# A change to a kernel

A Trainium2 kernel in raw Bass. Each change is traced through the code before it is run; then its result is given, and at the end why.

## The inputs

From the reference program:

~~~python
D_MODEL = 1024
BATCH = 1
SEQ = 512
DEPTH = 2
MEM_LEN = 256
EPS = 1e-6
SSM_HEADS = 16
SSM_HEAD_DIM = 64
D_SSM = SSM_HEADS * SSM_HEAD_DIM
SSM_GROUPS = 4
SSM_STATE = 128
SSM_CONV = 4
SSM_CHUNK = 128
CONV_CH = D_SSM + 2 * SSM_GROUPS * SSM_STATE
MLA_HEADS = 16
QK_NOPE = 64
QK_ROPE = 32
V_DIM = 64
Q_LORA = 384
KV_LORA = 256
D_ATTN = MLA_HEADS * V_DIM
ROPE_THETA = 10000.0
Q_BLOCK = 128
D_MIX = D_SSM + D_ATTN
_O1 = D_SSM
_O2 = _O1 + CONV_CH
_O3 = _O2 + SSM_HEADS
_O4 = _O3 + Q_LORA
_O5 = _O4 + KV_LORA
D_IN = _O5 + QK_ROPE
IN_SPLITS = (_O1, _O2, _O3, _O4, _O5)
MEM_HEADS = 4
MEM_HEAD_DIM = D_MODEL // MEM_HEADS
D_FF = 2816
FFN_CONV = 3
CTX_LEN = 256
GRID_W = 64
N_MIXERS = 3
HEAD_DIM = 64
N_HEADS = D_MODEL // HEAD_DIM
N_KV_HEADS = max(1, N_HEADS // 4)
NA_WIN_H = 8
NA_WIN_W = 16
NA_QCOLS = 16
NA_KCOLS = NA_QCOLS + NA_WIN_W
SWA_RADIUS = 128
D_FF_2 = ((8 * D_MODEL // 3 + 127) // 128) * 128
CONV_W = 3
RMS_EPS = 1e-6
NEG_INF = -1e30
def setup_inputs(seed=0):
    out = dict(first_inputs(seed))
    for name, value in second_inputs(seed + 1).items():
        if name != "x":
            out[name + "_2"] = value
    return out
def setup_inputs(seed=0):
    import zlib
    import numpy as np
    out = dict(_drawn_inputs(seed))
    spreads = {}
    factors = {'ssm_norm': 3.758,
     'q_norm': 4.401,
     'attn_out_norm': 3.351,
     'norm_mem_q': 8.0,
     'norm_mem_kv': 8.0,
     'norm_ffn': 3.464,
     'ffn_conv_b': 3.363,
     'g_attn_2': 8.0,
     'g_ffn_2': 6.501,
     'na_g_q_2': 8.0,
     'na_g_k_2': 8.0,
     'na_rpb_2': 6.698,
     'swa_g_q_2': 8.0,
     'swa_g_k_2': 8.0,
     'swa_sink_2': 8.0,
     'ffn_conv_b_2': 6.983}
    for name, (base, spread) in spreads.items():
        noise = np.random.default_rng([zlib.crc32(name.encode()), seed]).standard_normal(out[name].shape)
        drawn = base * np.exp(spread * noise) if base else spread * noise
        out[name] = jnp.asarray(drawn.astype(out[name].dtype))
    for name, factor in factors.items():
        out[name] = (out[name] * factor).astype(out[name].dtype)
    return out
~~~

## The kernel

This version passes the check below. Parts that the changes do not touch are left out, as marked.

~~~python
from contextlib import ExitStack
import numpy as np
import concourse.bass as bass
from concourse import mybir
F32 = mybir.dt.float32
F32R = mybir.dt.float32r
I32 = mybir.dt.int32
ALU = mybir.AluOpType
ACT = mybir.ActivationFunctionType
AX = mybir.AxisListType
P = 128
SEQ, CTX, DM = 512, 256, 1024
LAYERS = 2
KD = DM // P
QB = SEQ // P
EPS = 1e-6
SSM_HEADS, SSM_DIM, GROUPS, STATE = 16, 64, 4, 128
PER_GROUP = SSM_HEADS // GROUPS
# ... lines 19 to 21 left out
QL, KVL = 384 // P, 256 // P
MLA_HEADS, PAIRS = 16, 8
MEM = 256
MEM_HEADS = 4
FF = 2816 // P
FTAPS = 3
HEADS, HD, KV_HEADS = 16, 64, 4
# ... lines 29 to 59 left out
class Linear:
    def __init__(self, key, tile0, split0, chunk0, n_m, n_k):
        self.tile0, self.split0, self.chunk0, self.n_m, self.n_k = tile0, split0, chunk0, n_m, abs(n_k)
        self.split = key[0] not in WHOLE
        self.per_m = -(-n_k // 8) if n_k else 1
        self.tiles = n_m * self.per_m if n_k >= 0 else 2 * self.n_k // 2
        self.done = tile0 + self.tiles
        self.pairs = n_k < 0
        self.used, self.used0 = ("tile_used", split0) if self.split else ("raw_used", tile0)
def place_linears():
    at, tile, split, chunk = {}, 0, 0, 0
# ... lines 71 to 76 left out
        lin.freed = chunk
    return at, tile
def columns():
    at, n = {}, 0
    def add(name, k):
        nonlocal n
        at[name] = n
# ... lines 84 to 100 left out
def build(nc, a_stream, a_x, a_mem, a_ctx, a_pos, a_cols, a_const, a_bias, a_mod, a_out):
    L, n_tiles = place_linears()
    COL, n_cols = columns()
    with ExitStack() as stack:
# ... lines 105 to 110 left out
        def sem(name):
# ... lines 112 to 125 left out
        prob, probT = quarters[:, 0:2, :], quarters[:, 2:4, :]
# ... lines 127 to 138 left out
        sum2 = sb("sum2", [P, 2, 2])
        inv2 = sb("inv2", [P, 2, 2])
# ... lines 141 to 155 left out
        psf = ps[:, :, :].rearrange("p b n -> p (b n)")
        def cut(at, *shape, of=arena):
            n = int(np.prod(shape))
            assert at + n <= ARENA
            v = of[:, at:at + n]
            return v if len(shape) == 1 else v.rearrange(
                "p (" + " ".join("abc"[:len(shape)]) + ") -> p " + " ".join("abc"[:len(shape)]),
                **{k: s for k, s in zip("abc", shape)})
# ... lines 164 to 169 left out
        ident, ones = K("ident"), K("ones")
# ... lines 171 to 181 left out
        ytmp = cut(17920, SEQ)
        tcols = cut(22528, 3, 4 * 16)
# ... lines 184 to 189 left out
        cs_h = [prob[:, 0, 0:512], prob[:, 1, 0:512], probT[:, 0, 0:512], probT[:, 1, 0:512]]
# ... lines 191 to 193 left out
        m_in = cut(14336, KD, MEM)
        m_h, m_rest = cut_parts(16384, KD, MEM), cut_parts(12288, KD, MEM)
        m_q = cut(4096, KD, SEQ)
        m_k = cut(8192, KD, MEM)
        m_v = cut(10240, 2, DM)
        glu = cut(0, FF, SEQ)
# ... lines 200 to 212 left out
        q2 = cut(0, KD, SEQ)
        k2 = cut(4096, KD, SEQ + CTX)
        v2 = cut(10240, 6, DM)
        v2_swa = cut(7168, 6, KV_HEADS * HD)
        qc2 = cut(16384, KD, CTX)
        v2_shifted = nc.alloc_sbuf_tensor_at("v2_shifted", [P, 3, DM], F32, offset=place["rstd"])
        na_prob = [quarters[:, 2 * s:2 * s + 2, :].rearrange("p a b -> p (a b)") for s in range(2)]
        na_probT = [cut(20480 + 1024 * s, 1024) for s in range(2)]
        swa_prob = [cut(8704 + 1024 * s, 1024) for s in range(2)]
        swa_probT = [cut(11264 + 1024 * s, 1024) for s in range(3)]
        bias_of = [t[:, :, :].rearrange("p a b -> p (a b)").rearrange("p (a b k) -> p a b k", a=2, b=QB) for t in (sq, conv)]
        S = {}
        for name in ("mem_in", "pos_in", "cols_in", "const_in", "tables_in", "ctx_in", "stored", "tile_used", "lin_free",
                     "sq_ready", "sq_added", "norm_mm", "mixed", "squared_gain", "final_done", "turned_sum", "spread", "var_ready", "std_ready", "newton", "rstd_ready", "normed", "modded",
                     "conv_base", "conv_tap", "xbc_ready", "silu_ready", "glu_ready",
                     "h_half", "h_ready", "raw_half", "raw_used", "tile_half", "half_ready", "rest_ready", "gh_ready", "g_ready", "ang", "trig", "rope_done", "kpe_mul", "kpe_ready", "q_proj", "q_evac", "k_evac", "v_evac", "o_evac",
                     "mla_inv", "mla_pn", "sc_done", "biased", "max_raw", "nm_ready", "p_done", "ri_ready", "pn_done", "pt_done",
                     "pt_ready", "pv_done", "dt_a", "dt_d", "tcol", "xs_t", "xd_evac", "xd2_ready", "b_t", "b_evac", "cb_done",
                     "cb_evac", "csb_done", "ecs_ready", "t_ready", "e_ready", "m_ready", "st_done", "prev_step",
# ... lines 232 to 238 stand in the diff
        mod_landed = [sem(f"mod_landed{i}") for i in range(MOD_TILES)]
        x_in = [sem(f"x_in{k}") for k in range(KD)]
        def wait(eng, name, value):
            if not isinstance(value, int) or value > 0:
                eng.wait_ge(S[name] if isinstance(name, str) else name, value)
        def repeat(eng, count, body, tail=False, head=1):
            for i in range(head if count > 2 else 1):
# ... lines 246 to 254 left out
        class Norm:
            def __init__(self, n_chunks, width, features, exact=False, bank=4, pooled=False, tail=1, halves=True, turned=None, columns=1, slots=conv):
                self.i = len(norms)
                self.n, self.w, self.features, self.exact, self.bank = n_chunks, width, features, exact, bank
                self.columns, self.slots = columns, slots
                self.squares = 0 if not columns else n_chunks - 1 if pooled else n_chunks
                self.adds = n_chunks if pooled else max(0, n_chunks - tail - 1) if columns else 0
                self.tail = 0 if pooled else tail
                self.sums = 1 + self.tail if columns else 0
                self.halves = halves
                self.turned = turned
                self.turned0 = sum(m.turned is not None for m in norms)
                self.counted = columns < 2
                self.normed0 = sum(m.n * m.counted for m in norms)
                self.half0 = sum(m.n for m in norms if m.halves)
                self.sq0 = sum(m.squares for m in norms)
                self.add0 = sum(m.adds for m in norms)
                self.mm0 = sum(m.sums for m in norms)
                self.exact0 = sum(m.exact for m in norms)
                self.done = self.normed0 + n_chunks
                norms.append(self)
# ... lines 276 to 286 left out
            def ready(self, k):
                return [("normed", self.normed0 + k + 1)]
        class Unscaled:
            def __init__(self, n, gain_of, high, rest):
                self.at, self.scaled, self.gain_of, self.high, self.rest = n * KD, n // 2 * 2, gain_of, high, rest
        def pre_high_act(act, pre, ready, chunks):
            for k in chunks:
                for name, value in ready(k):
                    wait(act, name, value)
                act.activation(pre.high[k], x[:, k, :], ACT.Identity, scale=pre.gain_of(k)).then_inc(S["pre_high"], 1)
        def pre_rest_dve(dve, pre, chunks):
            for k in chunks:
                dve.wait_ge(S["pre_high"], pre.at + k + 1)
                dve.scalar_tensor_tensor(out=pre.rest[k], in0=x[:, k, :], scalar=pre.gain_of(k), in1=pre.high[k].bitcast(F32),
                                         op0=ALU.mult, op1=ALU.subtract).then_inc(S["pre_rest"], 1)
        def pre_scale_dve(dve, pre, lin, nm, to, name):
            dve.tensor_copy(rstd[:, :], nm.rows()).then_inc(S["pre_rows"], 1)
            dve.wait_ge(S["pre_rows"], pre.at // KD + 1)
# ... lines 305 to 307 left out
        def squares_act(act, nm, src, ready, chunks=None, before={}):
# ... lines 309 to 329 left out
        def norm_pe(pe, nm, only=None):
# ... lines 331 to 371 left out
        def inverse_dve(dve, nm, spread=True):
# ... lines 373 to 379 left out
            dve.reciprocal(r, t).then_inc(S["newton" if nm.exact else "rstd_ready"], 1)
# ... lines 381 to 410 left out
        def split_dve(dve, nm, src, gain_of, high, rest, shift=None, moved=None, chunks=None, before=None, inverse=True):
# ... lines 412 to 418 left out
            def leave(k):
                dve.wait_ge(S["half_ready"], nm.half0 + k + 1)
                to, top = rest(k), high(k).bitcast(F32)
                if moved:
                    ins = dve.tensor_tensor(to, moved(k), top, ALU.subtract)
                elif shift:
                    ins = dve.scalar_tensor_tensor(out=to, in0=slot(nm, k), scalar=shift(k), in1=top, op0=ALU.add,
                                                   op1=ALU.subtract)
                else:
                    ins = dve.tensor_tensor(to, slot(nm, k), top, ALU.subtract)
                ins.then_inc(S["rest_ready"], 1)
# ... lines 430 to 437 left out
        def high_act(act, nm, high, shift=None, moved=None, chunks=None):
            for k in chunks or range(nm.n):
                act.wait_ge(S["normed"], nm.normed0 + k + 1)
                to, of_ = high(k), slot(nm, k)
                if moved:
                    wait(act, "rest_ready", nm.half0 + k - 3)
                    act.activation(by_columns(moved(k), False), by_columns(of_, True), ACT.Identity, bias=shift(k))
                    act.activation(by_columns(to, False), by_columns(of_, True), ACT.Identity, bias=shift(k)).then_inc(S["half_ready"], 1)
                elif shift:
                    act.activation(to, of_, ACT.Identity, bias=shift(k)).then_inc(S["half_ready"], 1)
# ... lines 448 to 513 left out
        def highs(act, lin, then={}):
# ... lines 515 to 526 left out
        def twin_pe(pe, lin, nm, rhs, width, m0, after):
            for k in range(KD):
                if k in (0, 4):
                    for m in (m0, m0 + 1):
                        if k == 0:
                            pe.wait_ge(S["raw_half"], lin.split0 + m + 1)
                            if after:
                                wait(pe, "lin_free", after[m])
# ... lines 535 to 550 left out
        def unscaled_pe(pe, lin, pre, between, after):
            for n, (m, k0) in enumerate([(0, 0), (1, 0), (0, 4), (1, 4)]):
                t = (lin.tile0 + m) % 2
                if k0 == 0:
                    pe.wait_ge(S["raw_half"], lin.split0 + m + 1)
                    wait(pe, "lin_free", after[m])
                else:
                    pe.wait_ge(S["raw_used"], lin.tile0 + m + 1)
                for k in range(k0, k0 + 4):
                    block = slice(k * P, (k + 1) * P)
                    pe.wait_ge(S["pre_rest"], pre.at + k + 1)
# ... lines 562 to 565 left out
        def linear_pe(pe, lin, rhs, width, ready=lambda k: (), hook=None, midway=None, after=None, finish=True, head=1, twin=None, pre=None, between={}):
            u = steps(lin)
            if after is None:
                wait(pe, "lin_free", lin.chunk0)
            def chunk(i, j):
                first = isinstance(i, int) and i == 0 and j == 0
                if isinstance(i, int) and i * u + j < u:
                    if after and j in after:
                        wait(pe, "lin_free", after[j])
                else:
                    pe.wait_ge(S["lin_free"], lin.chunk0 + i * u + (j + 1 - u))
# ... lines 577 to 624 left out
        def linear_each(eng, lin, op, half=None, tail=False, head=1, ahead=0):
# ... lines 626 to 646 left out
        def rows_pe(pe, lin, lhs, n_tok, width, ready=lambda k: (), hook={}, after=None, bank=0):
            per = TILE // width
            for t in range(lin.tiles):
                half, t_in = divmod(t, KD // per)
                if t_in == 0 and after is None:
                    wait(pe, "lin_free", lin.chunk0)
                slot_at = (lin.tile0 + t) % 2
                pe.wait_ge(S["raw_half"], lin.split0 + t + 1)
                for kk in range(per):
# ... lines 656 to 658 left out
                    part = slice(kk * width, (kk + 1) * width)
                    for name, value in ready(k) if t < KD // per else ():
                        wait(pe, name, value)
                    for tok in range(n_tok):
                        x_h, x_r = lhs(k, tok)
                        at = bank + half * n_tok + tok
                        if k == 0 and after:
                            wait(pe, "lin_free", after.get(at, lin.chunk0))
# ... lines 667 to 675 left out
        def rows_act(act, lin, n_tok, width, dst, then={}, bank=0):
            per = KD * width // TILE
            for t in range(lin.tiles):
# ... lines 679 to 681 left out
                if t % per == per - 1:
                    act.wait_ge(S["tile_used"], lin.split0 + t + 1)
                    at = bank + t // per * n_tok
                    act.activation(dst(t // per), ps[:, at:at + n_tok, :width], ACT.Copy).then_inc(S["lin_free"], 1)
        class Pass:
            def __init__(self, n, u0, units):
                self.n, self.u0, self.units = n, u0, units
                self.scores, self.turned = (4 * 512, 5 * 512), (6 * 512, 7 * 512)
                self.prob, self.probT = prob, probT
# ... lines 691 to 698 left out
        def heads_of(a):
            return slice(a * HD, (a + 1) * HD)
        def att_pe(pe, A, p, half, par, first, last, fill={}):
# ... lines 702 to 720 left out
            def values(un, u0, n):
# ... lines 722 to 724 left out
                blocks = un["w"] // P
# ... lines 726 to 751 left out
        def att_dve(dve, A, p, half, par, first, last, then={}):
            def top(un, u0, n):
# ... lines 754 to 758 left out
                for i, (lo, hi, add) in enumerate(un["add"]):
                    part = psf[:, A.scores[n % 2] + lo:A.scores[n % 2] + hi]
                    dve.tensor_tensor(part, part, add, ALU.add).then_inc(S["biased"], 1)
# ... lines 762 to 781 left out
        def att_act(act, A, p, half, par, first, last, then={}):
# ... lines 783 to 809 left out
        MLA_UNITS, MEM_UNITS, NA_UNITS, SWA_UNITS = 2 * QB, MEM_HEADS * QB, QB + CTX // P, QB
# ... lines 811 to 816 left out
        B_NA = LAYERS * PAIRS * MLA_UNITS
        B_SWA = B_NA + PAIRS * QB
        INV_NA = LAYERS * MEM_UNITS
        INV_SWA = INV_NA + PAIRS * NA_UNITS
        class MlaUnit:
            def __init__(self, l, p, n):
                self.b, self.a, self.par = n // 2, n % 2, p % 2
                self.u = p * MLA_UNITS + n
                self.at = U_MLA[l] + self.u
                self.head = l * MLA_HEADS + 2 * p + self.a
                self.pair = l * PAIRS + p
                self.w = (self.b + 1) * P
                self.biased = B_MLA[l] + self.u + 1
                self.scores = ps[:, 3 + self.u % 3, 0:self.w]
                self.turned = ps[:, 6 + self.u % 2, 0:self.w]
                self.prob = conv[:, self.u % 4, 0:self.w]
                self.probT = quarters[:, self.u % 4, 0:self.w]
                self.c = slice(self.u % 4, self.u % 4 + 1)
# ... lines 835 to 837 left out
        lat_high, lat_rest = lat_spaces[:QL + KVL], lat_spaces[QL + KVL:]
        mw_space = hc_parts[:, 0:6, :].rearrange("p a b -> p (a b)")
        SECTIONS = [(0, QL * P), (QL * P, 2 * QL * P), (2 * QL * P, (2 * QL + KVL) * P)]
        mw_high = [mw_space[:, 0:QL * P], mw_space[:, 2 * QL * P:3 * QL * P], rstd_parts[:, 0:KVL * P]]
        mw_rest = [mw_space[:, QL * P:2 * QL * P], mw_space[:, 3 * QL * P:4 * QL * P], rstd_parts[:, KVL * P:2 * KVL * P]]
# ... lines 843 to 1071 left out
                pool.tensor_tensor(lat_rest[k], small[:, k, :], lat_high[k].bitcast(F32), ALU.subtract).then_inc(S["lat_rest"], 1)
# ... lines 1073 to 1232 left out
        def ssd_act(act, l):
# ... lines 1234 to 1238 left out
            for g in range(GROUPS):
# ... lines 1240 to 1242 left out
                for r in range(PER_GROUP):
# ... lines 1244 to 1248 left out
                    for c in range(QB):
                        cc = slice(c * P, (c + 1) * P)
                        ins = act.activation(mdec[:, r, cc], ps[:, r, cc], ACT.Relu, bias=tcol(1, c, g * PER_GROUP + r, 1), scale=-1.0)
# ... lines 1252 to 1263 left out
        def ssd_dve(dve, l):
# ... lines 1265 to 1268 left out
            for j in range(KD):
                dve.wait_ge(S["xs_t"], l * KD + j + 1)
                dve.tensor_tensor(xd[:, :, j * P:(j + 1) * P].rearrange("p c (h d) -> p c h d", h=2),
                                  ps[:, j % 2, :].rearrange("p (c h d) -> p c h d", c=QB, h=2),
                                  tcol(0, CC, 2 * j, 2).unsqueeze(3).to_broadcast([P, QB, 2, 64]), ALU.mult).then_inc(S["xd_evac"], 1)
            for g in range(GROUPS):
                dve.wait_ge(S["cb_done"], l * GROUPS + g + 1)
                dve.tensor_tensor(cbm[:, g, :].rearrange("p (c n) -> p c n", c=QB), ps[:, 4 + g % 2, :].rearrange("p (c n) -> p c n", c=QB),
                                  K("lower").unsqueeze(1).to_broadcast([P, QB, P]), ALU.mult).then_inc(S["cb_evac"], 1)
            for g in range(GROUPS):
# ... lines 1279 to 1285 left out
                for c in (1, 2):
                    dve.wait_ge(S["prev_step"], p0 + 2 * c - 1)
                    end = c * P + P - 1
                    dve.tensor_tensor(prevs[:, c, :].rearrange("p (r d) -> p r d", r=4), prevs[:, c - 1, :].rearrange("p (r d) -> p r d", r=4),
                                      ecs[:, :, end:end + 1].to_broadcast([P, 4, 64]), ALU.mult).then_inc(S["prev_step"], 1)
# ... lines 1291 to 1310 left out
        def ssd_pool(pool, l):
            for g in range(GROUPS):
# ... lines 1313 to 1316 left out
                for c in range(QB - 1):
                    ins = pool.tensor_tensor(xd2[:, c, :].rearrange("p (h d) -> p h d", h=4),
                                             xd[:, c, g * 256:(g + 1) * 256].rearrange("p (h d) -> p h d", h=4),
                                             tcol(2, c, 4 * g, 4).unsqueeze(2).to_broadcast([P, 4, 64]), ALU.mult)
                ins.then_inc(S["xd2_ready"], 1)
# ... lines 1322 to 1326 left out
        def xbc_act(act, l):
            def op(i, j, m):
# ... lines 1329 to 1332 left out
                act.wait_ge(S["lin_free"], L["xbc", l].chunk0 + m + 1)
# ... lines 1334 to 1340 left out
        at = 0
# ... lines 1342 to 1349 left out
        def taps_dve(dve, lin, base0, taps0, width, taps, then=None, half=None, head=1):
            inner = len(taps) - 1
            def op(i, j, m):
                dve.wait_ge(S["conv_base"], base0 + m + 1)
                for n, (w, shift) in enumerate(taps):
# ... lines 1355 to 1360 left out
                    dve.scalar_tensor_tensor(out=to, in0=of, scalar=w(m), in1=to, op0=ALU.mult, op1=ALU.add)\
                       .then_inc(S["conv_tap"] if n < inner else S["lin_free"], 1)
# ... lines 1363 to 1366 left out
        def up_act(act, lin, key_w, key_b, base_tap, pair0, width, down, then=None, head=1, pre=None):
            def op(i, j, m):
                if pre and isinstance(i, int) and i == 0 and j < 2:
                    act.wait_ge(S["pre_scaled"], pre.scaled + j + 1)
# ... lines 1371 to 1377 left out
                if j % 2:
                    act.wait_ge(S["lin_free"], lin.chunk0 + m)
# ... lines 1380 to 1388 left out
        def up_pool(pool, lin, pair0, width, down, split=True, then=None, head=1, ahead=0):
            def pair(i, q):
# ... lines 1391 to 1402 left out
                pool.wait_ge(S["lin_free"], lin.chunk0 + i * 4 + (2 * q + 2))
# ... lines 1404 to 1413 left out
        D_AT, at = {}, 0
# ... lines 1415 to 1418 left out
        def down_pe(pe, key, width, ready, hook={}):
            lin = L[key]
            for n in range(lin.tiles):
# ... lines 1422 to 1427 left out
                for m in range(4):
# ... lines 1429 to 1431 left out
                    for kk in range(2):
                        k = 2 * pair + kk
                        if k == 0 and half == 0:
                            wait(pe, "lin_free", lin.chunk0 - 3 + m)
# ... lines 1436 to 1459 left out
        def down_act(act, key, pair0, width, then={}):
# ... lines 1461 to 1467 left out
        def down_dve(dve, key, to, width, gate=None, then={}, split=False):
            lin = L[key]
            def add(half):
                for m in range(4 * half, 4 * half + 4):
                    if gate is None:
                        ins = dve.tensor_tensor(to[:, m, :], to[:, m, :], ps[:, m, :width], ALU.add)
                    else:
                        ins = dve.scalar_tensor_tensor(out=to[:, m, :], in0=ps[:, m, :width], scalar=gate(m), in1=to[:, m, :],
                                                       op0=ALU.mult, op1=ALU.add)
                    ins.then_inc(S["lin_free"], 1)
# ... lines 1478 to 1490 left out
        def down_pool(pool, key, then={}, inputs=None):
# ... lines 1492 to 1500 left out
        def residual_dve(dve, lin, to, width, gate=None, then=None, half=None):
            def op(i, j, m):
                if gate is None:
                    ins = dve.tensor_tensor(to[:, m, :], to[:, m, :], ps[:, j, :width], ALU.add)
                else:
                    ins = dve.scalar_tensor_tensor(out=to[:, m, :], in0=ps[:, j, :width], scalar=gate(m), in1=to[:, m, :],
                                                   op0=ALU.mult, op1=ALU.add)
                ins.then_inc(S["lin_free"], 1)
# ... lines 1509 to 1512 left out
        STEPS = 4 * MOD_TILES
# ... lines 1514 to 1520 left out
        def mod_tile_dve(dve, l, g, j):
            at = group_at(l, g)
            dve.wait_ge(mod_landed[j], at * 16 + 16)
            for kk in range(2):
                for v in range(2):
                    n, k = 4 * j + 2 * kk + v, 2 * j + kk
                    part, last = mod_tile[j][:, kk, :], n >= STEPS - 2
# ... lines 1528 to 1530 left out
                    if n < 2:
                        dve.tensor_scalar(mod_acc[v], part, cond[:, k, v:v + 1], None, ALU.mult).then_inc(S["mod_step"], 1)
# ... lines 1533 to 1589 left out
        def copy_act(act, lin, to, width, func=ACT.Copy, scale=1.0, then={}, skip=0):
            def op(i, j, m):
                if skip and isinstance(m, int) and m < skip:
                    return
                if skip and isinstance(m, int) and m == skip:
                    act.wait_ge(S["lin_free"], lin.chunk0 + skip)
                act.activation(to(m), ps[:, j, :width], func, scale=scale).then_inc(S["lin_free"], 1)
# ... lines 1597 to 1600 left out
        def o_high_act(act, at, evac, value, to, of_):
            act.wait_ge(S[evac], value)
# ... lines 1603 to 1608 left out
        def out_pe(pe, l, hook={}):
            lin = L["out", l]
            wait(pe, "lin_free", lin.chunk0)
            for n in range(lin.tiles):
# ... lines 1613 to 1615 left out
                if m >= 4 and not scan:
                    pe.wait_ge(S["lin_free"], lin.chunk0 + m - 3)
# ... lines 1618 to 1633 left out
        def out_residual_dve(dve, l, to, then={}):
            lin = L["out", l]
            for n in range(lin.tiles):
                m, scan = out_tile(n)
                if scan:
                    dve.wait_ge(S["tile_used"], lin.split0 + n + 1)
                    dve.tensor_tensor(to[:, m, :], to[:, m, :], ps[:, m % 4, :], ALU.add).then_inc(S["lin_free"], 1)
# ... lines 1641 to 1664 left out
        def mem_act(act, l):
            def out(hd):
                act.wait_ge(S["pv_done"], U_MEM[l] + (hd + 1) * QB)
# ... lines 1668 to 1671 left out
        N = []
# ... lines 1673 to 1690 left out
        QK_AT, at = {}, 0
# ... lines 1692 to 1695 left out
        def qk_pe(pe, key, rhs, width, ready=lambda k: (), also=None, after=None, midway=None, finish=True):
            q0 = QK_AT[key]
            def hook(i, j):
# ... lines 1699 to 1702 left out
                pe.matmul(ps[:, 4 + j % 2, :width], K("blocks"), sq[:, j, :width], start=True, stop=True).then_inc(S["qsq_mm"], 1)
                if also:
                    also(m)
            linear_pe(pe, L[key], rhs, width, ready, hook, midway, after, finish)
            return 4, lambda: hook((L[key].n_m - 1) // 4, (L[key].n_m - 1) % 4)
        def qk_act(act, key, width, scaled):
            q0 = QK_AT[key]
            scale, bias = (1.0, "hd_eps") if scaled else (1.0 / HD, "eps")
# ... lines 1711 to 1719 left out
        def qk_dve(dve, key, width, dst, gain_of, then=None, half=None):
            q0 = QK_AT[key]
            def op(i, j, m):
                dve.wait_ge(S["lin_free"], L[key].chunk0 + m)
                dve.wait_ge(S["qstd_ready"], q0 + m + 1)
                dve.reciprocal(rstd[:, :width], root_of[j % 2][:, :width]).then_inc(S["qrstd_ready"], 1)
                dve.wait_ge(S["qrstd_ready"], q0 + m + 1)
                dve.scalar_tensor_tensor(out=dst(m), in0=ps[:, j, :width], scalar=gain_of, in1=rstd[:, :width], op0=ALU.mult,
                                         op1=ALU.mult).then_inc(S["lin_free"], 1)
                if then:
                    then(m)
            linear_each(dve, L[key], op, half)
        def by_columns(v, natural):
            dims = dict(g=GRID_W // STRIPE, r=SEQ // GRID_W, c=STRIPE)
# ... lines 1734 to 1742 stand in the diff
                        self.units.append(Unit(n, block, heads, len(self.units)))
            def block_done(self, n):
                un = self.units[n]
                return un.block if un.heads[-1] == 1 else None
            def scores(self, n):
                un, at = self.units[n], n % 2 * 1024
                return psf[:, at:at + un.step * len(un.heads)].rearrange("p (a k) -> p a k", a=len(un.heads))[:, :, 0:un.w]
            def turned(self, n):
                un = self.units[n]
                return psf[:, TURNED:TURNED + un.step * len(un.heads)].rearrange("p (a k) -> p a k", a=len(un.heads))[:, :, 0:un.w]
            def cut(self, tiles, n):
                un = self.units[n]
                return tiles[n % len(tiles)][:, 0:un.step * len(un.heads)].rearrange("p (a k) -> p a k", a=len(un.heads))[:, :, 0:un.w]
        class Block:
            def __init__(self, p, kv, w, q, k, v, to, view=lambda t: t, add=()):
                self.p, self.kv, self.w, self.q, self.k, self.v, self.to, self.view, self.add = p, kv, w, q, k, v, to, view, add
        class Unit:
            def __init__(self, block, of_, heads, n):
                self.block, self.of, self.heads, self.n, self.w = block, of_, heads, n, of_.w
                self.step = 512 if len(heads) == 2 else 640
                self.c = slice(heads[0], heads[-1] + 1)
        def duo_pe(pe, D):
            def scores(n):
                un = D.units[n]
                wait(pe, "p_done", D.u0 + n - 1)
                for lo, hi, key in un.of.k:
                    for i, a in enumerate(un.heads):
                        for at, end in ((lo, hi),) if hi <= 512 or lo >= 512 else ((lo, 512), (512, hi)):
                            mm = pe.matmul(D.scores(n)[:, i, at:end], un.of.q(heads_of(a)), k2[heads_of(a), un.of.kv, key + at - lo:key + end - lo],
                                           start=True, stop=True)
                mm.then_inc(S["sc_done"], 1)
            def turn(n):
                pe.wait_ge(S["p_done"], D.u0 + n + 1)
# ... lines 1776 to 1781 stand in the diff
            def values(n):
                v = D.block_done(n)
# ... lines 1784 to 1795 stand in the diff
                        pT = D.cut(D.probT, n)[:, a, :] if block.w <= 512 else D.cut(D.probT, n - 1 + a)[:, 0, :]
                        mm = pe.matmul(psf[heads_of(a), VALUES:VALUES + P], block.v(b, a), pT[:, b * P:(b + 1) * P],
                                       start=b == 0, stop=b == block.w // P - 1)
                mm.then_inc(S["pv_done"], 1)
            N = len(D.units)
            for name, value in D.ready:
                wait(pe, name, value)
            scores(0)
            scores(1)
            for name, value in D.turn_ready:
                wait(pe, name, value)
            for n in range(N):
                if n >= 2:
                    values(n - 2)
                if n + 2 < N:
                    scores(n + 2)
                turn(n)
            values(N - 2)
            values(N - 1)
        def duo_exps_act(act, D, n):
            un = D.units[n]
            act.wait_ge(S["nm_ready"], D.u0 + n + 1)
            wait(act, "pt_done", D.u0 + n - 1)
            wait(act, "ri_ready", D.inv0 + un.block - 1)
# ... lines 1820 to 1825 stand in the diff
            if n >= len(D.probT):
# ... lines 1827 to 1833 stand in the diff
            dve.wait_ge(S["pv_done"], D.v0 + v + 1)
            dve.tensor_tensor(block.to, block.view(psf[:, VALUES:VALUES + P]), block.view(inv_row[:, :]), ALU.mult).then_inc(S[D.evac], 1)
        def na_blocks():
            out = []
            for p in range(PAIRS):
                cols_of = lambda a, p=p: slice(p * P + a * HD, p * P + (a + 1) * HD)
                def values(b, cols_of=cols_of):
                    def of_(kb, a):
                        if kb >= 2:
                            return v2[:, QB + kb - 2, cols_of(a)]
                        if b in (0, 3):
                            return v2[:, (0 if b == 0 else 2) + kb, cols_of(a)]
                        return v2_shifted[:, b - 1 + kb, cols_of(a)]
# ... lines 1847 to 1850 left out
                    k = [(0, 512, NA_AT[b])] if NA_AT[b] + NA_KEYS == SEQ else [(0, NA_KEYS, NA_AT[b]), (NA_KEYS, NA_KEYS + CTX, SEQ)]
                    to = by_columns(h[:, p, :], True)[:, :, 2 * b:2 * b + 2, :]
                    lat[b] = Block(p, p, NA_KEYS + CTX, q, k, values(b), to, lambda v: v.rearrange("p (g r c) -> p r g c", g=2, c=STRIPE),
                                   [(0, NA_KEYS, bias_of[p % 2][:, :, b, :])])
                for b in range(CTX // P):
                    q = lambda hs, p=p, b=b: qc2[hs, p, b * P:(b + 1) * P]
                    con.append(Block(p, p, CTX, q, [(0, CTX, SEQ)], lambda kb, a, cols_of=cols_of: v2[:, QB + kb, cols_of(a)],
                                     hc[:, p, b * P:(b + 1) * P]))
# ... lines 1859 to 1879 stand in the diff
            added = [0]
            def top(n):
                un = NA.units[n]
                dve.wait_ge(S["sc_done"], U_NA + n + 1)
                for lo, hi, bias in un.of.add:
                    dve.wait_ge(bias_in[un.of.p % 2], 32 * (un.of.p // 2 + 1))
# ... lines 1886 to 1896 stand in the diff
            N = len(NA.units)
            for n in range(N + 3):
                if n < N:
# ... lines 1900 to 1906 stand in the diff
                    rest_of_pair(p - 1, at == 5)
            rest_of_pair(PAIRS - 1, False)
            rest_of_pair(PAIRS - 1, True)
        def na_act(act):
            def high_of_pair(p, context):
                to, of_ = (oc_high, hc) if context else (o_high, h)
                done = (4, 6) if p else (6, 4)
                o_high_act(act, O_NA + p * 2 + context, "na_evac", p * NA_UNITS + done[context], to[:, p, :], of_[:, p, :])
            N = len(NA.units)
            for n in range(N + 1):
                if n < N:
                    duo_exps_act(act, NA, n)
                if n > 0:
                    duo_copy_act(act, NA, n - 1)
                p, at = divmod(n, NA_UNITS)
                if p and at in (3, 4) and n < N:
                    high_of_pair(p - 1, at == 4)
                if n == N - 3:
# ... lines 1925 to 1932 left out
        def rope2_pe(pe, m):
            pe.wait_ge(S["lin_free"], L["q", 1].chunk0 + m + 1 if m < KD else L["k", 1].chunk0 + m - KD + 1)
# ... lines 1935 to 1965 left out
        SWA = Duo(U_SWA, INV_SWA, swa_blocks(), swa_prob, swa_probT, "swa_evac",
                  [("lin_free", L["vc", 1].freed), ("roped", ROT0)], [])
        SWA.v0 = U_SWA
        def swa_pe(pe):
            duo_pe(pe, SWA)
        def swa_dve(dve):
            added = [0]
            def top(n):
# ... lines 1974 to 1976 left out
                for lo, hi, mask in un.of.add:
                    part = SWA.scores(n)[:, :, lo:hi]
                    dve.tensor_tensor(part, part, mask.unsqueeze(1).to_broadcast([P, len(un.heads), P]), ALU.add).then_inc(S["biased"], 1)
                    added[0] += 1
                dve.wait_ge(S["biased"], B_SWA + added[0])
# ... lines 1982 to 1984 left out
            def inverse(n):
                v = SWA.block_done(n)
                if v is None:
                    return
                dve.wait_ge(S["p_done"], U_SWA + n + 1)
                dve.wait_ge(S["sink_exp"], n + 1)
                dve.tensor_tensor(sum2[:, v % 2, :], sum2[:, v % 2, :], esink[:, v % 2, :], ALU.add).then_inc(S["sum_ready"], 1)
                dve.wait_ge(S["sum_ready"], v + 1)
                dve.reciprocal(inv2[:, v % 2, :], sum2[:, v % 2, :]).then_inc(S["ri_ready"], 1)
# ... lines 1994 to 1999 left out
            N, per = len(SWA.units), len(SWA.units) // PAIRS
# ... lines 2001 to 2010 left out
        def swa_act(act):
            def high_of_pair(p):
                o_high_act(act, O_SWA + p, "swa_evac", (p + 1) * SWA_UNITS, o_high[:, p, :], h[:, p, :])
            N, per = len(SWA.units), len(SWA.units) // PAIRS
            for n in range(N + 1):
                if n < N:
                    un = SWA.units[n]
                    duo_exps_act(act, SWA, n)
                    for a in un.heads:
                        ins = act.activation(esink[:, un.block % 2, a:a + 1], cols[:, COL["sink"] + 2 * un.of.p + a:COL["sink"] + 2 * un.of.p + a + 1],
                                             ACT.Exp, bias=top2[:, un.block % 2, a:a + 1])
                    ins.then_inc(S["sink_exp"], 1)
# ... lines 2023 to 2043 left out
        def freed(lin):
# ... lines 2045 to 2084 left out
        block = stack.enter_context(nc.Block())
# ... lines 2086 to 2101 left out
        def _(pe):
            pe.wait_ge(S["const_in"], 16)
            for l in range(LAYERS):
# ... lines 2105 to 2111 left out
                else:
                    def mix_sums():
                        pe.wait_ge(S["lin_free"], L["down", l - 1].freed)
# ... lines 2115 to 2128 left out
                pe.wait_ge(S["lin_free"], L["mq", l].freed)
# ... lines 2130 to 2134 left out
                if l == LAYERS - 1:
                    def context():
                        pe.wait_ge(S["lin_free"], L["down", l].chunk0 + 4)
# ... lines 2138 to 2143 left out
            for l in range(LAYERS):
# ... lines 2145 to 2167 left out
                else:
# ... lines 2169 to 2171 left out
                    def context_sums():
                        pe.wait_ge(S["lin_free"], L["downc", 0].freed)
# ... lines 2174 to 2187 left out
        def _(dve):
# ... lines 2189 to 2237 left out
            dve.tensor_scalar(nsink[:, :], cols[:, COL["sink"]:COL["sink"] + HEADS], -1.0, None, ALU.mult).then_inc(S["nsink_ready"], 1)
# ... lines 2239 to 2278 left out
        def _(act):
# ... lines 2280 to 2283 left out
            act.dma_start(posi[:, :], a_pos.to_broadcast([P, SEQ])).then_inc(S["pos_in"], 16)
# ... lines 2285 to 2506 left out
    half, rot = ROPE // 2, np.r_[ROPE // 2:ROPE, 0:ROPE // 2]
# ... lines 2508 to 2514 left out
        for at in (64, 96):
# ... lines 2516 to 2562 left out
    at, n = columns()
# ... lines 2564 to 2607 left out
    half = HD // 2
# ... lines 2609 to 2656 left out
~~~

## The check

Each version is built for the chip and then run in the instruction-level simulator with its race detector on. The run must end, and the outputs must be finite and agree with the reference within bounds. A version can fail by a data race, a semaphore race, a deadlock, NaN or inf, wrong values, a read of memory that it has not written, or a refusal by the build. The simulator fills memory that was never written with NaN and refuses most reads of bytes that still belong to an earlier tile.

## Change 1, to the kernel above

~~~diff
--- before.py
+++ after.py
@@ -232,7 +232,7 @@
                      "cs_ready", "y_done", "y_evac", "yz_ready", "cond_ready", "mod_step", "mod_summed",
                      "mod_ready", "gain_ready", "qsq_ready", "qsq_mm", "qstd_ready", "qrstd_ready", "rot_mm",
                      "rot_cos", "rot_sin", "roped", "shifted", "inv_spread", "inv_row", "sink_exp", "sum_ready", "mo_evac", "na_evac", "swa_evac", "o_high", "o_rest", "mo_high",
-                     "k_proj", "lat_high", "lat_rest", "mw_high", "mw_rest", "pre_high", "pre_rest", "pre_rows", "pre_scaled", "nsink_ready"):
+                     "k_proj", "lat_high", "lat_rest", "mw_high", "mw_rest", "pre_high", "pre_rest", "pre_rows", "pre_scaled", "p_half", "ri_half", "divided", "nsink_ready"):
             S[name] = sem(name)
         landed = [sem(f"landed{i}") for i in range(RING)]
         bias_in = [sem(f"bias_in{i}") for i in range(2)]
@@ -1734,9 +1734,10 @@
             return v.rearrange("p (r g c) -> p r g c" if natural else "p (g r c) -> p r g c", **dims)
         TURNED, VALUES, INVERSE = 5 * 512, 7 * 512, 4 * 512
         class Duo:
-            def __init__(self, u0, inv0, blocks, prob, probT, evac, ready, turn_ready):
+            def __init__(self, u0, inv0, blocks, prob, probT, evac, ready, turn_ready, value_ready={}, divided=False):
                 self.u0, self.inv0, self.blocks, self.evac = u0, inv0, blocks, evac
                 self.prob, self.probT, self.ready, self.turn_ready = prob, probT, ready, turn_ready
+                self.value_ready, self.divided = value_ready, divided
                 self.units = []
                 for n, block in enumerate(blocks):
                     for heads in [(0, 1)] if block.w <= 512 else [(0,), (1,)]:
@@ -1776,6 +1777,8 @@
                 wait(pe, "pt_ready", D.u0 + n)
                 un = D.units[n]
                 for i in range(len(un.heads)):
+                    if D.divided:
+                        pe.wait_ge(S["divided"], 2 * n + i + 1)
                     for b in range(un.w // P):
                         mm = pe.transpose(D.turned(n)[:, i, b * P:(b + 1) * P], D.cut(D.prob, n)[:, i, b * P:(b + 1) * P], ident)
                 mm.then_inc(S["pt_done"], 1)
@@ -1784,12 +1787,15 @@
                 if v is None:
                     return
                 block = D.blocks[v]
-                pe.wait_ge(S["ri_ready"], D.inv0 + v + 1)
                 wait(pe, D.evac, v)
-                for a in range(2):
-                    mm = pe.matmul(psf[heads_of(a), INVERSE:INVERSE + P], inv2[:, v % 2, a:a + 1].to_broadcast([P, HD]), ident,
-                                   start=True, stop=True)
-                mm.then_inc(S["inv_spread"], 1)
+                if not D.divided:
+                    pe.wait_ge(S["ri_ready"], D.inv0 + v + 1)
+                    for a in range(2):
+                        mm = pe.matmul(psf[heads_of(a), INVERSE:INVERSE + P], inv2[:, v % 2, a:a + 1].to_broadcast([P, HD]), ident,
+                                       start=True, stop=True)
+                    mm.then_inc(S["inv_spread"], 1)
+                if v in D.value_ready:
+                    wait(pe, *D.value_ready[v])
                 pe.wait_ge(S["pt_ready"], D.u0 + n + 1)
                 for b in range(block.w // P):
                     for a in range(2):
@@ -1820,6 +1826,8 @@
             for i, a in enumerate(un.heads):
                 ins = act.activation(D.cut(D.prob, n)[:, i, :], D.scores(n)[:, i, :], ACT.Exp, bias=top2[:, un.block % 2, a:a + 1],
                                      accum_out=sum2[:, un.block % 2, a:a + 1])
+                if D.divided and i == 0:
+                    ins.then_inc(S["p_half"], 1)
             ins.then_inc(S["p_done"], 1)
         def duo_copy_act(act, D, n):
             act.wait_ge(S["pt_done"], D.u0 + n + 1)
@@ -1827,7 +1835,11 @@
                 wait(act, "pv_done", D.v0 + D.units[n - len(D.probT)].block + 1)
             act.activation(D.cut(D.probT, n), D.turned(n), ACT.Copy).then_inc(S["pt_ready"], 1)
         def duo_out_dve(dve, D, v):
-            block, at = D.blocks[v], D.inv0 - INV_NA + v + 1
+            block, at = D.blocks[v], v + 1
+            if D.divided:
+                dve.wait_ge(S["pv_done"], D.v0 + v + 1)
+                dve.tensor_copy(block.to, block.view(psf[:, VALUES:VALUES + P])).then_inc(S[D.evac], 1)
+                return
             dve.wait_ge(S["inv_spread"], at)
             dve.tensor_copy(inv_row[:, :], psf[:, INVERSE:INVERSE + P]).then_inc(S["inv_row"], 1)
             dve.wait_ge(S["inv_row"], at)
@@ -1859,21 +1871,36 @@
                 out += [lat[0], lat[3]] + con + [lat[1], lat[2]] if p == 0 else [lat[0], lat[3], lat[1], lat[2]] + con
             return out
         NA = Duo(U_NA, INV_NA, na_blocks(), na_prob, na_probT, "na_evac", [("lin_free", L["v", 0].chunk0 + 1)],
-                 [("lin_free", L["v", 0].freed), ("shifted", 4)])
+                 [("lin_free", L["v", 0].freed)], {4: ("shifted", 4)}, divided=True)
         NA.v0 = U_NA
         def na_bias(pool, p):
             for a in range(2):
                 pool.dma_start(bias_of[p % 2][:, a, :, :], a_bias[2 * p + a]).then_inc(bias_in[p % 2], 16)
         def na_pool(pool):
+            def shift(half, side):
+                cs, there, here = slice(half * 512, half * 512 + 512), slice(side * 64, side * 64 + 64), slice(64 - side * 64, P - side * 64)
+                pool.wait_ge(S["lin_free"], L["v", 0].chunk0 + half + 1)
+                pool.tensor_copy(v2_shifted[there, :, cs], v2[here, side:side + 3, cs]).then_inc(S["shifted"], 1)
+            def divide(n):
+                un = NA.units[n]
+                for i, sem in enumerate(("ri_half", "ri_ready")):
+                    pool.wait_ge(S[sem], (INV_NA if i else 0) + n + 1)
+                    part = NA.cut(NA.prob, n)[:, i, :]
+                    pool.tensor_tensor(part, part, inv2[:, un.block % 2, i:i + 1].to_broadcast([P, un.w]), ALU.mult).then_inc(S["divided"], 1)
             pool.wait_ge(S["tile_used"], L["v", 0].split0 + L["v", 0].tiles)
-            for half in range(2):
-                pool.wait_ge(S["lin_free"], L["v", 0].chunk0 + half + 1)
-                cs = slice(half * 512, half * 512 + 512)
-                pool.tensor_copy(v2_shifted[0:64, :, cs], v2[64:P, 0:3, cs]).then_inc(S["shifted"], 1)
-                pool.tensor_copy(v2_shifted[64:P, :, cs], v2[0:64, 1:4, cs]).then_inc(S["shifted"], 1)
-            for p in range(2, PAIRS):
-                pool.wait_ge(S["biased"], B_NA + (p - 1) * QB)
-                na_bias(pool, p)
+            shift(0, 0)
+            shift(0, 1)
+            for n in range(len(NA.units)):
+                if n <= 2:
+                    pool.wait_ge(S["shifted"], n + 2)
+                divide(n)
+                if n in (0, 1):
+                    pool.wait_ge(S["divided"], 2 * n + 2)
+                    shift(1, n)
+                p, at = divmod(n, NA_UNITS)
+                if at == 0 and 1 <= p < PAIRS - 1:
+                    pool.wait_ge(S["biased"], B_NA + p * QB)
+                    na_bias(pool, p + 1)
         def na_pe(pe):
             duo_pe(pe, NA)
         def na_dve(dve):
@@ -1886,11 +1913,15 @@
                     part = NA.scores(n)[:, :, lo:hi]
                     dve.tensor_tensor(part, part, bias, ALU.add).then_inc(S["biased"], 1)
                     added[0] += 1
-                    dve.wait_ge(S["biased"], B_NA + added[0])
+                if n >= 1:
+                    inverse(n - 1)
+                dve.wait_ge(S["biased"], B_NA + added[0])
                 dve.tensor_reduce(top2[:, un.block % 2, un.c], NA.scores(n), AX.X, ALU.max, negate=True).then_inc(S["nm_ready"], 1)
             def inverse(v):
+                dve.wait_ge(S["p_half"], v + 1)
+                dve.reciprocal(inv2[:, v % 2, 0:1], sum2[:, v % 2, 0:1]).then_inc(S["ri_half"], 1)
                 dve.wait_ge(S["p_done"], U_NA + v + 1)
-                dve.reciprocal(inv2[:, v % 2, :], sum2[:, v % 2, :]).then_inc(S["ri_ready"], 1)
+                dve.reciprocal(inv2[:, v % 2, 1:2], sum2[:, v % 2, 1:2]).then_inc(S["ri_ready"], 1)
             def rest_of_pair(p, context):
                 top, of_, to = (oc_high, hc, hc_parts) if context else (o_high, h, h_parts)
                 o_rest_dve(dve, O_NA + p * 2 + context, top[:, p, :], to[:, p, :], of_[:, p, :])
@@ -1900,7 +1931,7 @@
                     top(n)
                 if n >= 3:
                     duo_out_dve(dve, NA, n - 3)
-                if 1 <= n <= N:
+                if n == N:
                     inverse(n - 1)
                 p, at = divmod(n, NA_UNITS)
                 if p and at in (4, 5) and n < N:
~~~

### Trace

1. Hunk by hunk.
- The semaphore list gains `p_half`, `ri_half` and `divided`.
- `Duo.__init__` gains `value_ready` and `divided`.
- `turn` in `duo_pe` waits on `divided` per head before it transposes `prob` into banks 5 and 6.
- `values` drops the bank 4 spread of `inv2` when divided, and may wait on `value_ready`.
- `duo_exps_act` increments `p_half` after head 0.
- `duo_out_dve` uses `at = v + 1`, with a plain `tensor_copy` from bank 7 when divided.
- `NA` moves `shifted` from `turn_ready` to block 4 and sets `divided=True`.
- `na_pool` interleaves the shifts, the in-place division of `prob` and the bias DMAs.
- `top` in `na_dve` calls `inverse(n - 1)` between the bias add and the reduce. `inverse` becomes two reciprocals on `inv2`/`sum2`.
- The loop calls `inverse` directly only at `n == N`.

2. Shapes. The value blocks treat `kb >= 2` as context, so `NA_KEYS` is 256. Latent blocks have w = 512 and context blocks w = 256. Both satisfy `block.w <= 512`, so every NA unit has heads (0, 1), block index equals unit index, and N = 8 * 6 = 48. The counts 2 per unit for `divided` and 1 per unit for `p_half`, `ri_half` and `ri_ready` therefore fit. The `ri_ready` total over NA stays 48, which agrees with `INV_SWA`.

3. New Pool operands. `part` is a slice of `quarters` in SBUF and `inv2[...]` is [P, 1] broadcast to [P, w], also SBUF. Pool touches no PSUM, which the Trainium skill's PSUM page forbids. Each core reads and writes its own partitions in the division. The in-place access is element for element.

4. Can the division run before exp or the reciprocal? For head 0: exp 0 increments `p_half` to n+1, DVE waits `p_half >= v + 1`, writes `inv2[.., 0:1]`, increments `ri_half`, and Pool waits `ri_half >= n + 1`. For head 1: `p_done >= U_NA+v+1`, then `ri_ready`, which Pool waits at `INV_NA + n + 1`. Trip 0 waits 1 and INV_NA+1; trip 20 waits 21 and INV_NA+21; trip 47 waits 48 and INV_NA+48. While Pool scales head 0, ACT may write head 1, at different columns. Both heads are chained to their producers.

5. Can the transpose read undivided data? `turn(n)` waits `divided >= 2n+1` before head 0 and `2n+2` before head 1. For n=47 that is 95 and 96, the last two increments. Only Pool raises this semaphore, one count per head in order.

6. Is `prob` overwritten too soon? exp(n) waits `pt_done >= u0+n-1`, so the transposes of n-2 are done, and these followed both divisions. The two-slot `prob` is safe.

7. Is `inv2` overwritten while Pool still reads it? `inverse(v+2)` runs inside `top(v+3)`, after `sc_done >= U_NA+v+4`. PE issues `scores(v+3)` in iteration v+1, after `turn(v)` waited `divided >= 2v+2`. For v=0: `scores(3)` comes after `turn(0)`, which waited 2. The final `inverse(47)` at n=48 follows `top(47)`, whose scores came after `turn(44)`; slot 1 was last read by division 45. It also follows `duo_out_dve(45)`, which waits on `pv_done` from `values(45)` in PE iteration 47, after `turn(45)` and `turn(46)`. That orders division 45 as well.

8. `sum2`: exp(n) waits `ri_ready >= inv0+n-1`, so the reciprocal of head 1 for n-2 is complete. Head 0's reciprocal for n-2 is an earlier Vector instruction, and the page states that queue is strict FIFO. In any case Pool waited `ri_half` for it before `divided`, which PE waited on before `pt_done`, which exp(n) also waits on. That closes head 0 by semaphores alone.

9. Deadlock through the moved `inverse`. `top(n)` blocks on exp(n-1). That needs `nm_ready` n (set by `top(n-1)`), transposes of n-3, and `inverse(n-3)`, which ran in `top(n-2)`. Transposes of n-3 need division n-3, hence that same inverse.
- n=1: `scores(1)` is issued before any turn, and exp(0) needs only `top(0)`.
- n=2: `scores(2)` is in PE iteration 0, before `turn(0)`, and waits for exp(0) only.
- n=20: `scores(20)` follows `values(16)`, needing `na_evac` 16, given by `duo_out_dve(15)` in DVE trip 18.
- n=48: `duo_out_dve(45)` precedes `inverse(47)`; `values(45)` comes before `turn(47)` in PE iteration 47, and `turn(46)` needs `inverse(46)` from `top(47)`.

No cycle appears.

10. The pair-end work. ACT at n=6p+3 runs `high_of_pair` after copy(6p+2), whose division needs `inverse(6p+2)` in `top(6p+3)`. DVE waits for that high only in trip 6p+4. The context part sits one trip later on both engines. For p=1 the latent high wants `na_evac` 6, produced in DVE trip 8, while ACT asks at 9. All satisfiable.

11. Shifts. Side 0 gives there 0:64, here 64:128, chunks 0:3; side 1 gives there 64:128, here 0:64, chunks 1:4. These match the removed copies. Pool waits `shifted` 2, 3, 4 at n = 0, 1, 2, all already issued by then. Order of pair 0 is lat0, lat3, con0, con1, lat1, lat2, so `v2_shifted` is first read at v=4, where `value_ready` waits 4. Later blocks follow on PE. `shift(1, ..)` waits for `chunk0+2`, and `turn_ready` still holds `v.freed` before banks 5 to 7 are used and `v2` is read.

12. Bias. At n=6p for p=1..6 Pool waits `biased >= B_NA+4p` and loads pair p+1. This frees the buffer of pair p-1, whose four adds are counted. The removed loop had the same pairs 2..7 and thresholds. Division 6p needs only `top(6p+1)`, while the new bias is wanted at `top(6p+6)`. In `top` the reduce still waits `B_NA+added[0]`; context units add nothing and meet an old value.

13. SWA after the edit. NA no longer raises `inv_spread` or `inv_row`, so SWA counts begin at 1, and `at = v + 1` matches. The printed waits for SWA agree. Its bank 4 spread still waits `ri_ready` and `evac`.

14. Bank 7. `duo_out_dve` waits `pv_done >= v0+v+1`; `values` waits `na_evac >= v` before overwriting. The copy has the destination and view shapes of the removed multiply.

15. Left out: what ACT does at `n == N - 3`, and what Pool must do after `na_pool`, which now ends after division 47 rather than after pair 5's adds. A wait inside NA on later Pool work would hang; no printed line shows one. The total of semaphores also cannot be formed.

16. Weighing. No fault follows from the printed lines. Dividing before the value product gives the same mathematics. The riskiest new access is Pool's read of `inv2` against the reciprocal two units later, closed by `pe.wait_ge(S["divided"], 2 * n + i + 1)` ahead of `scores(n + 2)` in the next iteration. The forecast is a pass, with the unseen Pool work as the remaining doubt.

Verdict before the run: it passes the check (chance of passing: 86 in 100).

### Result

The version passed the check. It also gave the right result on a Trainium2 chip.

## Why change 1 passed

A near version failed with a data race:

~~~text
RaceCondition: Serialization hazard (Pool instruction with Q7 core 0 reading SBUF partitions 64-79 then Pool instruction with Q7 core 4 reading SBUF partitions 64-79): the earlier instruction is Pool instruction #876 and engine Pool is only synchronized with Pool instructions through #875 when the current instruction issues; two Q7 cores both reading, or both writing, the same 16 SBUF partitions at the same time can corrupt data and hang the Pool engine (seen on trn2 hardware). Make the Pool engine wait for the earlier instruction's completion before it issues the current one.
Earlier instruction:
[cut]
~~~

From that version to this one:

~~~diff
--- before.py
+++ after.py
@@ -1892,6 +1892,9 @@
             shift(0, 1)
             for n in range(len(NA.units)):
+                if n <= 2:
+                    pool.wait_ge(S["shifted"], n + 2)
                 divide(n)
                 if n in (0, 1):
+                    pool.wait_ge(S["divided"], 2 * n + 2)
                     shift(1, n)
                 p, at = divmod(n, NA_UNITS)
~~~

The fragile place is the Pool queue, where `shift` and `divide` use different core-to-partition maps. In `shift(half, 0)` the source `v2[64:P]` starts at partition 64, so Q7 core 0 reads partitions 64-79. In `divide` the operands start at 0, so core 4 reads and writes 64-79. By the message, two cores both reading, or both writing, those partitions at once can corrupt data and hang the Pool engine. The GPSIMD page adds that consecutive Pool instructions are no barrier between cores.

The kept version orders each change of map. `pool.wait_ge(S["shifted"], n + 2)` demands 2, 3 and 4 before divisions 0, 1 and 2. `pool.wait_ge(S["divided"], 2 * n + 2)` demands 2 and 4 before `shift(1, 0)` and `shift(1, 1)`. The two shifts of half 0 both start their sources and destinations so that core 0 takes the first 16 partitions of each; no two cores share a block there.

The near version lacks exactly these waits. Its message, core 0 reading then core 4 reading 64-79, fits a side 0 shift followed by a division, likely `shift(0, 0)` and `divide(0)`. The `ri_half` wait does not help: the first divisions' inverses do not depend on `shifted`, which PE needs only at block 4. This version passed in the simulator and also gave the right result on a chip.

The trace in hindsight. The trace reached the pass without naming the hazard that decides it. Step 3 covers the cores within a division only; step 11 shows that the `shifted` waits can be met, not what they order, and no step looks at the `divided` wait before `shift(1, n)`.

Step 9 has two false words. "`scores(2)` ... waits for exp(0) only": PE first passes the `turn_ready` wait on `L["v", 0].freed`. "exp(0) needs only `top(0)`": it also waits `pt_done` at U_NA-1 and `ri_ready` at INV_NA-1, counts of earlier phases. Neither makes a cycle.

Step 16 names the wrong scores: `scores(n + 2)` is issued in iteration n, before `turn(n)` waits on `divided`. The `scores` call that follows that wait in the next iteration is `scores(n + 3)`, as step 7 has it. The read of `inv2` is still closed, because `inverse(n + 2)` runs in `top(n + 3)`.

Step 15 rested on left-out Pool and ACT work and an unknown semaphore total; the run settles both doubts.

To carry over. When Pool instructions whose operands start at partition 64 are interleaved with full 128-partition ones, map each operand's cores from its own start partition and find a completion wait at every switch between the two forms.
